# A change to a kernel

A Trainium2 kernel in Tile. Each change is traced through the code before it is run; then its result is given, and at the end why.

## The inputs

From the reference program:

~~~python
D_MODEL = 1024
BATCH = 1
SEQ = 256
DEPTH = 2
N_MIXERS = 2
N_ATTN_LAYERS = (DEPTH + 1) // 2
N_SSD_LAYERS = DEPTH // 2
MEM_LEN = 256
EPS = 1e-6
DA_HEAD_DIM = 64
DA_N_HEADS = D_MODEL // (2 * DA_HEAD_DIM)
DA_QK_WIDTH = DA_N_HEADS * 2 * DA_HEAD_DIM
DA_V_WIDTH = DA_N_HEADS * 2 * DA_HEAD_DIM
DA_IN_WIDTH = 2 * DA_QK_WIDTH + DA_V_WIDTH
Q_BLOCK = 128
ROPE_THETA = 10000.0
SSD_EXPAND = 2
SSD_D_INNER = SSD_EXPAND * D_MODEL
SSD_HEAD_DIM = 64
SSD_N_HEADS = SSD_D_INNER // SSD_HEAD_DIM
SSD_N_GROUPS = 8
SSD_HEADS_PER_GROUP = SSD_N_HEADS // SSD_N_GROUPS
SSD_D_STATE = 128
SSD_CONV_WIDTH = 4
SSD_CONV_DIM = SSD_D_INNER + 2 * SSD_N_GROUPS * SSD_D_STATE
SSD_IN_WIDTH = SSD_D_INNER + SSD_CONV_DIM + SSD_N_HEADS
SSD_CHUNK = 128
XA_N_HEADS = 4
XA_HEAD_DIM = D_MODEL // XA_N_HEADS
FFN_HIDDEN = 2816
kernel_name = "hybrid_diffattn_mamba2_macaron_memxattn"
~~~

The reference program's inputs, by name, type and shape:

~~~text
x: float32 [1, 256, 1024]
mem: float32 [1, 256, 1024]
positions: int32 [1, 256]
ffn1_norm: float32 [2, 1024]
ffn1_w_gate: float32 [2, 1024, 2816]
ffn1_w_up: float32 [2, 1024, 2816]
ffn1_w_down: float32 [2, 2816, 1024]
mix_norm: float32 [2, 1024]
da_w_in: float32 [1, 1024, 3072]
da_lambda_q1: float32 [1, 64]
da_lambda_k1: float32 [1, 64]
da_lambda_q2: float32 [1, 64]
da_lambda_k2: float32 [1, 64]
da_subln: float32 [1, 128]
da_w_out: float32 [1, 1024, 1024]
ssd_w_in: float32 [1, 1024, 6176]
ssd_conv_w: float32 [1, 4, 4096]
ssd_conv_b: float32 [1, 4096]
ssd_dt_bias: float32 [1, 32]
ssd_A_log: float32 [1, 32]
ssd_D: float32 [1, 32]
ssd_gnorm: float32 [1, 2048]
ssd_w_out: float32 [1, 2048, 1024]
xa_norm: float32 [2, 1024]
xa_mem_norm: float32 [2, 1024]
xa_w_q: float32 [2, 1024, 1024]
xa_w_kv: float32 [2, 1024, 2048]
xa_w_o: float32 [2, 1024, 1024]
ffn2_norm: float32 [2, 1024]
ffn2_w_gate: float32 [2, 1024, 2816]
ffn2_w_up: float32 [2, 1024, 2816]
ffn2_w_down: float32 [2, 2816, 1024]
final_norm: float32 [1024]
~~~

## The kernel

This version passes the check below. Parts that the changes do not touch are left out, as marked.

~~~python
from contextlib import ExitStack
import concourse.bass as bass
import concourse.tile as tile
from concourse import mybir
from concourse._compat import with_exitstack
F32 = mybir.dt.float32
F32R = mybir.dt.float32r
BF16 = mybir.dt.bfloat16
I32 = mybir.dt.int32
AF = mybir.ActivationFunctionType
ALU = mybir.AluOpType
AX = mybir.AxisListType
P = 128
S = 256
# ... lines 15 to 18 left out
EPS = 1e-6
AHEAD = 2
T = dict(gate=5.5, hid=3.0, turn=1.3, row=5.0, rot=5.5, probs=(1.0, 4.0, 7.0, 10.0), tp=8.5, heads=4.5, otp=6.5,
         xprobs=5.0, xtp=5.5, xo=3.0, evac=1.5)
TWO_PI = 6.283185307179586
C_ID, C_TRIU, C_MASK, C_INV, C_W = 0, 128, 256, 384, 416
# ... lines 25 to 30 left out
def _pieces(step):
# ... lines 32 to 36 left out
    for _ in range(3):
        c = Fraction(_b12(float(t)))
        out.append(float(c / Fraction(step)))
# ... lines 40 to 42 left out
def trunk(ctx, tc, a, out):
    nc = tc.nc
    const = ctx.enter_context(tc.tile_pool(name="const", bufs=1))
# ... lines 46 to 50 left out
    sm = ctx.enter_context(tc.tile_pool(name="sm", bufs=3))
# ... lines 52 to 59 left out
    def work(name, n=512, dt=F32):
        return wk.tile([P, n], dt, name=name, tag="v" if n <= 256 else "w")
    ident = const.tile([P, P], F32, name="ident")
    nc.scalar.dma_start(ident, a["cst"][:, C_ID:C_ID + P])
    rows0 = const.tile([KT + 1, P], F32, name="rows0")
    nc.scalar.dma_start(rows0, a["rows0"])
    h = [[const.tile([P, 512], F32, name=f"h{t}{c}") for c in range(2)] for t in range(2)]
# ... lines 67 to 72 left out
    cst = const.tile([P, C_W - P], F32, name="cst")
    triu = cst[:, C_TRIU - P:C_TRIU]
    neghalf = const.tile([P, 16], F32, name="neghalf")
    nc.gpsimd.memset(neghalf, -0.5)
    class Pipe:
# ... lines 78 to 80 left out
        def after(self, us, f):
            self.q.append((self.t + us, f))
# ... lines 83 to 89 left out
        def when(self, us, cond, f):
            self.after(us, lambda: f() if cond() else self.when(0.6, cond, f))
# ... lines 92 to 100 left out
    pipe = Pipe()
    units = []
    written = []
    class W:
        def __init__(self, src, k0, nk, c0, n):
            self.src, self.k0, self.nk, self.c0, self.n = src, k0, nk, c0, n
            self.t = None
        def load(self, k=None, nk=None):
# ... lines 109 to 116 left out
            nc.sync.dma_start(self.t[:, k:k + nk, :], self.src[r0:r0 + nk * P, self.c0:self.c0 + self.n]
                              .rearrange("(k p) c -> p k c", p=P))
    class Gran:
        def __init__(self, k0, nk, *parts, eng=None):
            self.k0, self.nk, self.parts, self.eng = k0, nk, parts, eng or nc.vector
            self.hi = None
        def split(self):
# ... lines 124 to 130 left out
            for w, c0, n in self.parts:
                w.load()
                src = w.t[:, self.k0 - w.k0:self.k0 - w.k0 + self.nk, c0:c0 + n]
                hv = self.hi[:, :, o:o + n]
                nc.scalar.copy(hv, src)
                self.eng.tensor_tensor(self.lo[:, :, o:o + n], src, hv.bitcast(F32), op=ALU.subtract)
# ... lines 137 to 143 left out
    def use(gr):
        for g in gr:
            ready(g.at + AHEAD + 1)
            yield g
    def run_units():
        for gs, _ in units:
            for g in gs:
                g.at = len(grans)
                grans.append(g)
# ... lines 153 to 168 left out
    def proj(kind, src, c0, ncol, norm, name, fins, eng=None):
        nk = 2048 // ncol
        ws = [W(src, k, nk, c0, ncol) for k in range(0, KT, nk)]
        for i, fin in enumerate(fins):
            def run(*gr, fin=fin):
                ps = v2(acc(name))
                for g in use(gr):
                    for k in range(g.nk):
                        kt = g.k0 + k
                        xh, xl = pipe.need(norm.x, kt)
                        for j in range(2):
                            js = slice(j * P, (j + 1) * P)
                            flags = (kt == 0 and j == 0, kt == KT - 1 and j == 1)
                            if kind == "a":
                                mm3(ps[:, j, :], g.hi[:, k, js], g.lo[:, k, js], xh, xl, *flags)
                            else:
                                mm3(ps[:, j, :], xh[:, js], xl[:, js], g.hi[:, k, :], g.lo[:, k, :], *flags)
                        pipe.pe(0.72)
                fin(ps)
            units.append(([Gran(k, 4, (ws[k // nk], 256 * i, 256), eng=eng if k and not i else None) for k in (0, 4)], run))
    def wide(parts, norm, name, fin, eng=None, single=False):
        ws = [[W(src, k, 4, c0, n) for k in range(0, KT, 4)] for src, c0, n in parts]
        def run(*gr):
            ps = [acc(name) for _ in range(2)]
            for g in use(gr):
                for k in range(g.nk):
                    kt = g.k0 + k
                    xh, xl = pipe.need(norm.x, kt)
                    if single and kt < 4:
                        for i, (l, r) in enumerate(((xh, g.hi), (xl, g.hi), (xh, g.lo))):
                            for t in range(2):
                                nc.tensor.matmul(ps[t], lhsT=l[:, t * P:(t + 1) * P], rhs=r[:, k, :],
                                                 start=kt == 0 and i == 0, stop=False)
                        pipe.pe(1.36)
                        continue
                    for t in range(2):
                        ts = slice(t * P, (t + 1) * P)
                        mm3(ps[t], xh[:, ts], xl[:, ts], g.hi[:, k, :], g.lo[:, k, :], kt == 0, kt == KT - 1)
                        pipe.pe(0.68)
            fin(ps)
        cut = [(k, 1) for k in range(KT)] if single else ((0, 2), (2, 2), (4, 2), (6, 2))
        units.append(([Gran(k, nk, *((w[k // 4], 0, n) for w, (_, _, n) in zip(ws, parts)),
                            eng=eng if k in ((3, 5) if single else (6,)) else None) for k, nk in cut], run))
    def out_b(src, nkt, lhs, fin, both=False):
        banks = [[], []]
        def run(*gr, half):
            if not banks[half]:
                banks[half] += [acc("out") for _ in range(2)]
            for g in use(gr):
                for k in range(g.nk):
                    kt = g.k0 + k
                    for t in range(2):
                        xh, xl = pipe.need(lhs, kt)
                        ts = slice(t * P, (t + 1) * P)
                        mm3(banks[half][t], xh[:, ts], xl[:, ts], g.hi[:, k, :], g.lo[:, k, :], kt == 0, kt == nkt - 1)
                        pipe.pe(0.68)
                    if kt == nkt - 1:
                        fin(half, banks[half])
        ks = range(0, nkt, 4)
        for half, k0 in ([(c, k) for k in ks for c in range(2)] if both else [(c, k) for c in range(2) for k in ks]):
            nk = min(4, nkt - k0)
            w = W(src, k0, nk, half * 512, 512)
            for k in range(k0, k0 + nk, 2):
                units.append(([Gran(k, 2, (w, 0, 512))], lambda *gr, half=half: run(*gr, half=half)))
    def split_act(dst_hi, dst_lo, src, scale):
        if not isinstance(src, (list, tuple)):
            dst_hi, dst_lo, src, scale = [dst_hi], [dst_lo], [src], [scale]
        for h_, s_, c_ in zip(dst_hi, src, scale):
# ... lines 237 to 245 stand in the diff
    class Norm:
        def __init__(self, gcol, first=False):
            self.g = gcol
            self.first = first
            self.src = h
            self.x = []
            self.ss = sm.tile([P, 16], F32, name="nss", tag="nss")
            self.n = 0
        def square(self, c):
            for t in range(2):
                junk = work("sq")
                nc.scalar.activation(junk, h[t][c], AF.Square, accum_out=self.ss[:, 2 * c + t:2 * c + t + 1])
            self.n += 1
            if self.n == 2:
                s = sm.tile([P, 16], F32, name="nsum", tag="nsum")
                nc.vector.tensor_tensor(s[:, 0:2], self.ss[:, 0:2], self.ss[:, 2:4], op=ALU.add)
                self.col = rpow(s[:, 0:2], 1.0 / D, 2, "rcol")
                if self.first:
                    pipe.after(1.5, self.scaled)
        def scaled(self):
            self.src = [[slot("hn") for _ in range(2)] for _ in range(2)]
            for c in range(2):
                for t in range(2):
                    nc.scalar.activation(self.src[t][c], h[t][c], AF.Copy, scale=self.col[:, t:t + 1])
                pipe.after(1.5 + 1.5 * c, lambda c=c: self.turn(c))
        def flip(self, c, i):
            ps = v2(small_ps("xt"))
            for j in range(2):
                f = (2 * i + j) * P
                for t in range(2):
                    nc.tensor.transpose(ps[:, j, t * P:(t + 1) * P], self.src[t][c][:, f:f + P], ident)
            return ps
        def put(self, k, *pss):
            x = [tuple(xp.tile([P, S], F32R, name=n, tag=n) for n in ("xh", "xl")) for _ in pss]
            split_act([xh for xh, _ in x], [xl for _, xl in x], pss, [self.g[:, k + j:k + j + 1] for j in range(len(pss))])
            self.x += x
        def turn(self, c):
            for i in range(2):
                ps = self.flip(c, i)
                self.put(4 * c + 2 * i, ps[:, 0, :], ps[:, 1, :])
        def add(self, c):
# ... lines 287 to 291 left out
    def v2(t, j=2):
        return t.rearrange("p (j t) -> p j t", j=j)
    def upd(scale, norm):
        def fin(c, ps):
            for t in range(2):
                if scale == 1.0:
                    nc.vector.tensor_tensor(h[t][c], ps[t], h[t][c], op=ALU.add)
                else:
                    nc.vector.scalar_tensor_tensor(h[t][c], ps[t], scale, h[t][c], op0=ALU.mult, op1=ALU.add)
            norm.add(c)
        return fin
    cols0 = const.tile([P, KT + 1], F32, name="cols0")
    def begin(norm):
        nc.scalar.activation(lam, neghalf[:, 0:4], AF.Silu)
# ... lines 306 to 319 left out
        for i in range(2):
            ps = norm.flip(0, i)
            for j in range(2):
                k = 2 * i + j
                norm.put(k, ps[:, j, :])
# ... lines 325 to 327 left out
        def second():
            a = [norm.flip(1, i) for i in range(2)]
            for k in (4, 5, 6, 7):
                norm.put(k, a[k // 2 - 2][:, k % 2, :])
# ... lines 332 to 334 left out
        pipe.after(9.5, lambda: [norm.square(c) for c in range(2)])
        pipe.after(8.0, load_params)
    first_norm = nrm = Norm(cols0)
    pos_i = const.tile([P, 2], I32, name="pos")
    rows12 = slot("rows12")[:, :2 * P].rearrange("p (i c) -> p i c", i=2)
    rowpos = {nm: r for nm, r, _ in _rows()}
    vec = const.tile([P, 96], F32, name="vec")
    dtb, alog, dsk = vec[:, 0:32], vec[:, 32:64], vec[:, 64:96]
# ... lines 343 to 346 left out
    memt = [const.tile([P, S], F32, name=f"mem{j}") for j in range(KT)]
    mcol = const.tile([P, 16], F32, name="mcol")
    mnat = [[None, None], [None, None]]
    cols1 = const.tile([P, P], F32, name="cols1")
    cols2 = const.tile([P, P], F32, name="cols2")
    cossin = const.tile([P, 4, 32], F32, name="cossin")
    cos, sin = cossin[:, 0:2, :], cossin[:, 2:4, :]
    lam = const.tile([P, 4], F32, name="lam")
    mask_bf = const.tile([P, 3 * P], BF16, name="mask_bf")
    id_bf = const.tile([P, P], BF16, name="id_bf")
# ... lines 357 to 365 left out
    def param_cols():
        for src, dst in ((rows12[:, 0, :], cols1), (rows12[:, 1, :], cols2)):
            ps = small_ps("pcol")
            nc.tensor.transpose(ps[:, :P], src, ident)
            nc.vector.tensor_copy(dst, ps[:, :P])
# ... lines 371 to 381 left out
    def mem_prep():
        mss = sm.tile([P, 16], F32, name="mss", tag="mss", bufs=1)
        for t in range(2):
            for c in range(2):
                junk = work("junkm", 512)
                nc.scalar.activation(junk, mnat[t][c], AF.Square, accum_out=mss[:, 2 * c + t:2 * c + t + 1])
        nc.vector.tensor_tensor(mss[:, 4:6], mss[:, 0:2], mss[:, 2:4], op=ALU.add)
        nc.vector.tensor_scalar(mcol[:, 2:4], mss[:, 4:6], 1.0 / D, EPS, op0=ALU.mult, op1=ALU.add)
        nc.gpsimd.tensor_tensor(mcol[:, 0:2], mcol[:, 2:4], neghalf[:, 0:2], op=ALU.pow)
        for t in range(2):
            for c in range(2):
                nc.scalar.activation(mnat[t][c], mnat[t][c], AF.Copy, scale=mcol[:, t:t + 1])
        def turn(j):
# ... lines 395 to 397 left out
            nc.scalar.copy(memt[j], ps[:, :S])
        for j in range(KT):
            pipe.after(6.0 + 1.0 * j, lambda j=j: turn(j))
    def lam_col():
        pr = work("lampr", 128).rearrange("p (c d) -> p c d", c=2)
        l4 = lqk.rearrange("p (c t) d -> p c t d", t=2)
        tc.keep_in_program_order(nc.vector.tensor_tensor(pr, l4[:, :, 0, :], l4[:, :, 1, :], op=ALU.mult))
        nc.vector.tensor_reduce(lam[:, 0:2], pr, axis=AX.X, op=ALU.add)
# ... lines 406 to 409 left out
    def rope_tables():
        def work(name, n):
            return sm.tile([P, 64], F32, name=name, tag=name, bufs=2)
        ang = work("ang", S)
# ... lines 414 to 419 left out
        tot = work("tot", S)
        rest = ang
        first = True
        for step in (2.0 ** 19, 2.0 ** 7, 2.0 ** -5):
            big = 1.5 * 2.0 ** 23 * step
            part = work("part", S)
            v.tensor_scalar(part, rest, big, big, op0=ALU.add, op1=ALU.subtract)
            nr = work("nrest", S)
# ... lines 428 to 430 left out
            f = work("frac", S)
            k = work("whole", S)
            v.tensor_scalar(f, part, c1, None, op0=ALU.mult)
            v.tensor_scalar(k, f, 12582912.0, 12582912.0, op0=ALU.add, op1=ALU.subtract)
            v.tensor_tensor(f, f, k, op=ALU.subtract)
            v.scalar_tensor_tensor(f, part, c2, f, op0=ALU.mult, op1=ALU.add)
            if first:
                v.scalar_tensor_tensor(tot, part, c3, f, op0=ALU.mult, op1=ALU.add)
                first = False
            else:
                v.scalar_tensor_tensor(f, part, c3, f, op0=ALU.mult, op1=ALU.add)
                v.tensor_tensor(tot, tot, f, op=ALU.add)
        v.scalar_tensor_tensor(tot, rest, 1.0 / TWO_PI, tot, op0=ALU.mult, op1=ALU.add)
        k = work("whole2", S)
        v.tensor_scalar(k, tot, 12582912.0, 12582912.0, op0=ALU.add, op1=ALU.subtract)
        v.tensor_tensor(tot, tot, k, op=ALU.subtract)
        neg = work("neg", S)
        v.scalar_tensor_tensor(neg, tot, -1.0, tot, op0=ALU.mult, op1=ALU.max)
        v.tensor_scalar(neg, neg, -1.0, 0.25, op0=ALU.mult, op1=ALU.add)
        v.tensor_scalar(tot, tot, TWO_PI, 3.1415925, op0=ALU.mult, op1=ALU.min)
        v.tensor_scalar(tot, tot, -3.1415925, None, op0=ALU.max)
        nc.scalar.activation(cos.rearrange("p t f -> p (t f)"), neg, AF.Sin, scale=TWO_PI)
        nc.scalar.activation(sin.rearrange("p t f -> p (t f)"), tot, AF.Sin)
    def ffn_hidden(nm, l, norm, extra=None):
        hid = []
        box = {}
        def gated(c, ps, n):
            def run():
                box[c] = [work("gs") for _ in range(2)]
                for t in range(2):
                    nc.scalar.activation(box[c][t][:, :n], ps[t][:, :n], AF.Silu, scale=norm.col[:, t:t + 1])
# ... lines 462 to 469 left out
        def up_fin(c, o=0, n=512):
            def fin(ps):
# ... lines 472 to 474 left out
                for t in range(2):
                    nc.vector.scalar_tensor_tensor(us[t][:, :n], ps[t][:, o:o + n], norm.col[:, t:t + 1], us[t][:, :n],
# ... lines 477 to 482 left out
        def turn(us, n):
            for i in range(0, n // P, 2):
                tp = v2(small_ps("htp"))
# ... lines 486 to 488 left out
                hi = v2(slot("hid_hi", F32R))
                lo = v2(slot("hid_lo", F32R))
                nc.scalar.copy(hi, tp)
                nc.vector.tensor_tensor(lo, tp, hi.bitcast(F32), op=ALU.subtract)
                for j in range(2):
                    hid.append((hi[:, j, :], lo[:, j, :]))
        wg, wu = a[nm + "_w_gate"][l], a[nm + "_w_up"][l]
        first = {} if units else dict(single=True, eng=nc.gpsimd)
        for c in range(HID // 512):
            wide([(wg, c * 512, 512)], norm, "gate", gate_fin(c), **first)
            first = {}
            wide([(wu, c * 512, 512)], norm, "up", up_fin(c))
        c = HID // 512
        wide([(wg, c * 512, 256), (wu, c * 512, 256)], norm, "gateup", up_fin(c, 256, 256))
        return hid
    def ffn(nm, l, norm, nxt, extra=None):
        hid = ffn_hidden(nm, l, norm, extra)
        out_b(a[nm + "_w_down"][l], NHT, hid, upd(0.5, nxt))
    def diff_attention(norm, nxt, kv):
        w_in = a["da_w_in"][0]
# ... lines 509 to 513 left out
        def tables():
            t = const.tile([P, 6, 32], F32, name="cossinr")
            for i in range(2):
                nc.vector.tensor_scalar(t[:, i, :], cos[:, i, :], norm.col[:, i:i + 1], None, op0=ALU.mult)
                nc.vector.tensor_scalar(t[:, 2 + i, :], sin[:, i, :], norm.col[:, i:i + 1], None, op0=ALU.mult)
            nc.vector.tensor_scalar(t[:, 4:6, :], t[:, 2:4, :], -1.0, None, op0=ALU.mult)
            tab["t"] = t
        def rope(ps, key):
            b4 = [P, 8, 2, 32]
            r = "p (h x f) -> p h x f"
            rot = []
            for t in range(2):
# ... lines 526 to 528 left out
                nc.vector.tensor_tensor(t1.rearrange(r, x=2, f=32), x, c.unsqueeze(1).unsqueeze(1).broadcast_to(b4), op=ALU.mult)
                o = t2.rearrange(r, x=2, f=32)
                b3 = [P, 8, 32]
                nc.vector.tensor_tensor(o[:, :, 0, :], x[:, :, 1, :], n.unsqueeze(1).broadcast_to(b3), op=ALU.mult)
                nc.vector.tensor_tensor(o[:, :, 1, :], x[:, :, 0, :], s.unsqueeze(1).broadcast_to(b3), op=ALU.mult)
                nc.gpsimd.tensor_tensor(t1, t1, t2, op=ALU.add)
                rot.append(t1)
            def turn():
                for i in range(2):
                    tp = v2(small_ps("qkt"))
# ... lines 539 to 542 left out
                    q = v2(slot("qk"))
                    nc.scalar.copy(q, tp)
# ... lines 545 to 559 left out
        def probs(c, j):
# ... lines 561 to 571 left out
            for b in range(2):
# ... lines 573 to 576 left out
                p = work("p", 384)
                nc.scalar.activation(p[:, 0:128], s[:, 0:128], AF.Exp, scale=0.125,
                                     bias=st[:, 4 + 2 * b:5 + 2 * b], accum_out=st[:, 8 + 2 * b:9 + 2 * b])
                nc.scalar.activation(p[:, 128:384], s[:, 128:384], AF.Exp, scale=0.125,
                                     bias=st[:, 5 + 2 * b:6 + 2 * b], accum_out=st[:, 9 + 2 * b:10 + 2 * b])
                ps.append(p)
            nc.vector.reciprocal(st[:, 12:16], st[:, 8:12])
            nc.vector.tensor_scalar(st[:, 14:16], st[:, 14:16], nlam, None, op0=ALU.mult)
            for qb, sl in ((0, slice(0, 128)), (1, slice(128, 384))):
                nc.vector.tensor_scalar(ps[0][:, sl], ps[0][:, sl], st[:, 12 + qb:13 + qb], None, op0=ALU.mult)
                nc.vector.scalar_tensor_tensor(ps[0][:, sl], ps[1][:, sl], st[:, 14 + qb:15 + qb], ps[0][:, sl],
                                               op0=ALU.mult, op1=ALU.add)
            def turn():
# ... lines 590 to 592 left out
                at = slot("at")[:, :384]
                nc.scalar.copy(at, tp[:, 0:384])
                ats[2 * c + j] = at
            pipe.after(T["tp"], turn)
        def v_fin(c0):
            def fin(pv):
                for c in range(c0, c0 + 2):
                    v = v2(slot("v"))
                    cs = slice((c - c0) * 256, (c - c0 + 1) * 256)
                    for t in range(2):
                        nc.scalar.activation(v[:, t, :], pv[t][:, cs], AF.Copy, scale=norm.col[:, t:t + 1])
                    pipe.when(T["heads"] + 1.5 * (c - c0), lambda c=c: {2 * c, 2 * c + 1} <= ats.keys(), lambda c=c, v=v: heads(c, v))
# ... lines 605 to 607 left out
        def heads(c, v):
            po = acc("po").rearrange("p (j q e) -> p j q e", j=2, q=2)
            for j in range(2):
                at = ats[2 * c + j]
                vs = v[:, :, j * P:(j + 1) * P]
                nc.tensor.matmul(po[:, j, 0, :], lhsT=at[:, 0:128], rhs=vs[:, 0, :], start=j == 0, stop=False)
                nc.tensor.matmul(po[:, j, 1, :], lhsT=at[:, 128:256], rhs=vs[:, 0, :], start=False, stop=False)
                nc.tensor.matmul(po[:, j, 1, :], lhsT=at[:, 256:384], rhs=vs[:, 1, :], start=False, stop=j == 1)
            ss = sm.tile([P, 16], F32, name="ss", tag="ss")
            pof = po.rearrange("p j q e -> p (j q) e")
            for i in range(4):
                junk = work("junk", S)
                nc.scalar.activation(junk[:, :P], pof[:, i, :], AF.Square, accum_out=ss[:, i:i + 1])
            rc = rpow(ss[:, 0:4], 1.0 / P, 4, "orc")
            on = work("on").rearrange("p (i e) -> p i e", i=4)
            nc.vector.tensor_tensor(on, pof, rc[:, 0:4].unsqueeze(2).broadcast_to([P, 4, P]), op=ALU.mult)
            def turn():
# ... lines 625 to 630 left out
                for j in range(2):
                    ot[2 * c + j] = (hi[:, j * S:(j + 1) * S], lo[:, j * S:(j + 1) * S])
            pipe.after(T["otp"], turn)
        for c in range(2):
            wide([(w_in, c * 512, 512)], norm, "q", proj_fin(("q", c)))
            wide([(w_in, 1024 + c * 512, 512)], norm, "k", proj_fin(("k", c)))
        for c in range(2):
            wide([(w_in, 2048 + c * 512, 512)], norm, "v", v_fin(2 * c))
        kv.k_units(kv.k_split, cs=(0,))
        out_b(a["da_w_out"][0], KT, ot, upd(1.0, nxt), both=True)
    def split2(src, name):
        hi = v2(slot(name + "_hi", F32R))
        lo = v2(slot(name + "_lo", F32R))
        nc.scalar.copy(hi, src)
        nc.vector.tensor_tensor(lo, src, hi.bitcast(F32), op=ALU.subtract)
        return hi, lo
    class MemKV:
# ... lines 648 to 655 left out
        def prep(self):
            self.x.clear()
            for j in range(KT):
                if j % 2 == 0:
                    mh, ml = slot("mh", F32R), slot("ml", F32R)
                xh, xl = (m[:, j % 2 * S:(j % 2 + 1) * S] for m in (mh, ml))
                split_act(xh, xl, memt[j], self.g[:, j:j + 1])
                self.x.append((xh, xl))
        def k_units(self, then=None, cs=(0, 2)):
            def fin(c):
                def run(ps):
# ... lines 667 to 670 left out
                    k = v2(slot("mk"))
                    pipe.after(T["evac"], lambda: nc.scalar.copy(k, ps))
                    self.k[c] = k
                return run
            for c in cs:
                proj("a", a["xa_w_kv"][self.l], c * 256, 512, self, "mk", [fin(c), fin(c + 1)])
    def cross_attention(l, norm, kv, nxt):
# ... lines 678 to 680 left out
        def q_fin(c):
            def fin(ps):
# ... lines 683 to 686 left out
                if not sq:
                    sq.append(sm.tile([P, 16], F32, name="xsq", tag="xsq", bufs=2))
                    nc.vector.tensor_scalar(sq[0][:, 0:2], norm.col[:, 0:2], 0.0625, None, op0=ALU.mult)
# ... lines 690 to 692 left out
        def probs(c, q):
            sc = v2(acc("xs"))
# ... lines 695 to 702 left out
            p = v2(work("xp"))
            for qb in range(2):
                nc.scalar.activation(p[:, qb, :], sc[:, qb, :], AF.Exp, scale=sq[0][:, qb:qb + 1],
                                     bias=st[:, 2 + qb:3 + qb], accum_out=st[:, 4 + qb:5 + qb])
# ... lines 707 to 709 left out
            def turn():
                tp = v2(small_ps("xtp"))
# ... lines 712 to 715 left out
            pipe.after(T["xtp"], turn)
        def v_fin(c0):
            def fin(ps):
                vs = {c: (v2(slot("mv_hi", F32R)), v2(slot("mv_lo", F32R))) for c in (c0, c0 + 1)}
                def part(c, t):
                    return ps[t][:, (c - c0) * 256:(c - c0 + 1) * 256]
                for t in range(2):
                    for c in vs:
                        nc.scalar.copy(vs[c][0][:, t, :], part(c, t))
                    for c in vs:
                        nc.vector.tensor_tensor(vs[c][1][:, t, :], part(c, t), vs[c][0][:, t, :].bitcast(F32), op=ALU.subtract)
                for c, (vh, vl) in vs.items():
                    pipe.when(T["xo"] + 1.0 * (c - c0), lambda c=c: c in pts, head(c, vh, vl))
            return fin
        def head(c, vh, vl):
            def run():
                po = v2(acc("xo"))
                for e in range(2):
                    for m in range(2):
                        es = slice(e * P, (e + 1) * P)
                        mm3(po[:, e, :], vh[:, m, es], vl[:, m, es], pts[c][0][:, m, :], pts[c][1][:, m, :],
                            e == 0 and m == 0, e == 1 and m == 1)
                hi, lo = split2(po, "xo")
                for e in range(2):
                    ot[2 * c + e] = (hi[:, e, :], lo[:, e, :])
            return run
        if l == 0:
            kv.k_units(kv.k_split, cs=(2,))
        for c in (0, 2):
            proj("a", a["xa_w_q"][l], c * 256, 512, norm, "xq", [q_fin(c), q_fin(c + 1)])
        for c in (0, 2):
            wide([(a["xa_w_kv"][l], 1024 + c * 256, 512)], kv, "mv", v_fin(c))
        out_b(a["xa_w_o"][l], KT, ot, upd(1.0, nxt), both=True)
    def ssd(norm, nxt, kv):
        w_in = a["ssd_w_in"][0]
        gn = cols1[:, rowpos["ssd_gnorm"]:rowpos["ssd_gnorm"] + 16]
        cb_ = cols1[:, rowpos["ssd_conv_b"]:rowpos["ssd_conv_b"] + 32]
        d32 = [P, 2, 32]
        dt = const.tile(d32, F32, name="dt")
        av = const.tile(d32, F32, name="av")
# ... lines 756 to 761 stand in the diff
        yt = [None] * 16
        S_ = [{} for _ in range(8)]
        evac = T["evac"]
        def z0_dt_unit():
            w, w2 = W(w_in, 0, KT, 0, 256), W(w_in, 0, KT, 6144, 32)
            def run(*gr):
                ps = [acc("zdt")[:, :288] for _ in range(2)]
                for g in use(gr):
                    for k in range(g.nk):
                        kt = g.k0 + k
                        for t in range(2):
                            xh, xl = pipe.need(norm.x, kt)
                            mm3(ps[t], xh[:, t * P:(t + 1) * P], xl[:, t * P:(t + 1) * P],
                                g.hi[:, k, :], g.lo[:, k, :], kt == 0, kt == KT - 1)
                            pipe.pe(0.4)
                def then():
                    zs0 = v2(slot("zs"))
                    for t in range(2):
                        nc.scalar.copy(zs0[:, t, :], ps[t][:, 0:256])
                    held.append(zs0)
                    dt_steps([p[:, 256:288] for p in ps])
                pipe.after(evac, then)
            units.append(([Gran(k, n, (w, 0, 256), (w2, 0, 32)) for k, n in ((0, 3), (3, 3), (6, 2))], run))
        def dt_steps(pd):
            xd = const.tile(d32, F32, name="dtx")
            u = const.tile(d32, F32, name="dtu")
            s = const.tile(d32, F32, name="dts")
            s2 = const.tile(d32, F32, name="dts2")
            nega = const.tile([P, 32], F32, name="nega")
            for t in range(2):
                v.tensor_tensor(xd[:, t, :], pd[t], dtb, op=ALU.add)
            v.scalar_tensor_tensor(u, xd, -1.0, xd, op0=ALU.mult, op1=ALU.min)
            nc.scalar.activation(nega, alog, AF.Exp)
            def second():
                nc.scalar.activation(u, u, AF.Exp)
                pipe.after(1.0, third)
            def third():
                v.tensor_scalar(s, u, 2.0, None, op0=ALU.add)
                v.reciprocal(s, s)
                v.tensor_tensor(s, s, u, op=ALU.mult)
                v.tensor_tensor(s2, s, s, op=ALU.mult)
                v.tensor_scalar(dt, s2, 2.0 / 17, None, op0=ALU.mult)
                for c in (15, 13, 11, 9, 7, 5, 3):
                    v.scalar_tensor_tensor(dt, dt, 2.0 / c, s2, op0=ALU.add, op1=ALU.mult)
# ... lines 806 to 811 stand in the diff
            pa = small_ps("acs")
            nc.tensor.matmul(pa[:, 0:64], lhsT=triu, rhs=av.rearrange("p t h -> p (t h)"), start=True, stop=False)
            nc.tensor.matmul(pa[:, 64:96], lhsT=triu[:, P - 1:P].broadcast_to([P, P]), rhs=av[:, 0, :],
                             start=False, stop=True)
            pt = small_ps("acst")
            for c in range(2):
                nc.tensor.matmul(pt[0:32, c * P:(c + 1) * P], lhsT=av[:, c, :], rhs=triu, start=c == 0, stop=c == 1)
            def out_of_psum():
                acst = const.tile([32, 2, P], F32, name="acst")
                v.tensor_copy(acst, pt[0:32, 0:2 * P].rearrange("p (c l) -> p c l", c=2))
                v.tensor_copy(acs, pa[:, 0:64].rearrange("p (t h) -> p t h", t=2))
                v.tensor_tensor(dte, pa[:, 64:96], acs[:, 0, :], op=ALU.subtract)
                scr = dram.tile([32, 2, P], F32, name="scr")
                nc.sync.dma_start(scr, acst)
                def exps():
                    nc.scalar.activation(eacs, acs[:, 1, :], AF.Exp)
                    nc.scalar.activation(dte, dte, AF.Exp)
                pipe.after(1.5, exps)
                def spread(g):
                    for c in range(2):
# ... lines 832 to 842 stand in the diff
            for r in range(4):
                i = 4 * g + r
                nc.scalar.activation(e[:, r, :], e[:, r, :], AF.Relu, scale=-1.0, bias=acs[:, c, i:i + 1])
        def decay2(g):
            for c in range(2):
                nc.scalar.activation(E[g, c], E[g, c], AF.Exp, scale=-1.0)
        def conv(ps, ch, name, wait):
            o = v2(slot(name))
            def tap(k, j):
# ... lines 852 to 858 stand in the diff
                for k in (2, 1, 0):
# ... lines 860 to 871 stand in the diff
            return t.unsqueeze(2).broadcast_to([P, 4, 64])
# ... lines 873 to 884 stand in the diff
            hs = slice(4 * g, 4 * g + 4)
            s = S_[g]
            def xs_fin(ps):
# ... lines 888 to 900 stand in the diff
                tb = small_ps("tb")
                nc.tensor.transpose(tb[:, 0:P], s["b"][:, 0:P], ident)
                pcb = small_ps("pcb").rearrange("p (c l) -> p c l", l=P)
                for c in range(2):
                    cs = slice(c * P, (c + 1) * P)
# ... lines 906 to 914 stand in the diff
            def turn_x():
                tx = v2(small_ps("tx"))
                for t in range(2):
                    for j in range(2):
                        nc.tensor.transpose(tx[:, t, j * P:(j + 1) * P], s["xs"][:, j, t * P:(t + 1) * P], ident)
                def go():
                    xn = v2(slot("xn"))
                    nc.scalar.copy(xn, tx)
                    xd = v2(slot("xd"))
                    r24 = "p t (r e) -> p t r e"
                    bh = [P, 2, 4, 64]
                    nc.gpsimd.tensor_tensor(xd.rearrange(r24, r=4), xn.rearrange(r24, r=4),
                                            dt[:, :, hs].unsqueeze(3).broadcast_to(bh), op=ALU.mult)
# ... lines 928 to 936 stand in the diff
                nc.tensor.matmul(pst, lhsT=s["bn"], rhs=s["xe"], start=True, stop=True)
                py = v2(acc("py"))
                for c in range(2):
                    for r in range(4):
                        e = slice(r * 64, (r + 1) * 64)
                        nc.tensor.matmul(py[:, c, e], lhsT=E[g, c][:, r, :], rhs=s["xd"][:, c, e],
                                         start=c == 0 and r == 0, stop=c == 1 and r == 3)
                def go():
                    s["st"] = work("state", S)
                    nc.scalar.copy(s["st"], pst)
                    s["y"] = v2(slot("y"))
                    v.tensor_tensor(s["y"], py, s["xn"], op=ALU.add)
                    pipe.when(2.5, lambda: "zs" in s, state)
                pipe.after(evac, go)
            def state():
                pof = small_ps("pof")[:, :S]
                nc.tensor.matmul(pof, lhsT=s["c"][:, P:2 * P], rhs=s["st"], start=True, stop=True)
                y = s["y"]
                ss = sm.tile([P, 16], F32, name="yss", tag="ss")
# ... lines 956 to 962 stand in the diff
                    for t in range(2):
                        junk = work("junk", S)
                        nc.scalar.activation(junk, y[:, t, :], AF.Square, accum_out=ss[:, t:t + 1])
                def scale():
                    for t in range(2):
# ... lines 968 to 974 stand in the diff
                ty = v2(small_ps("ty"))
                for j in range(2):
                    for t in range(2):
                        nc.tensor.transpose(ty[:, j, t * P:(t + 1) * P], s["y"][:, t, j * P:(j + 1) * P], ident)
                def go():
                    hi = v2(slot("y_hi", F32R))
                    lo = v2(slot("y_lo", F32R))
                    js = range(2)
                    split_act([hi[:, j, :] for j in js], [lo[:, j, :] for j in js], [ty[:, j, :] for j in js],
                              [gn[:, 2 * g + j:2 * g + j + 1] for j in js])
                    for j in js:
                        yt[2 * g + j] = (hi[:, j, :], lo[:, j, :])
                pipe.after(0.7, go)
            crosses[g] = cross
            return xs_fin, z_fin
        written.append(len(units))
        kv.k_units(cs=(0,))
        z0_dt_unit()
        kv.k_units(cs=(2,))
        for i in range(4):
# ... lines 995 to 1006 stand in the diff
        y = h
        fn = []
        fss = sm.tile([P, 16], F32, name="fss", tag="fss", bufs=1)
        def final_gain():
            for c in range(2):
                fn.append(slot("fn"))
                nc.gpsimd.dma_start(fn[c], a["vec"][352 + c * 512:352 + (c + 1) * 512].partition_broadcast(P))
        hid = ffn_hidden("ffn2", 1, norm, {4: final_gain})
        def mms(o, t, g, k, cs, kt, stop):
            xh, xl = pipe.need(hid, kt)
            ts = slice(t * P, (t + 1) * P)
            mm3(o, xh[:, ts], xl[:, ts], g.hi[:, k, cs], g.lo[:, k, cs], kt == 0, stop)
            pipe.pe(0.68 * (cs.stop - cs.start) / 512)
        def evac(o, t, q):
            yv = y[t][q // 2][:, q % 2 * 256:q % 2 * 256 + 256]
            nc.vector.scalar_tensor_tensor(yv, o, 0.5, yv, op0=ALU.mult, op1=ALU.add)
            junk = work("junk", S)
            nc.vector.scalar_tensor_tensor(junk, yv, 1.0, yv, op0=ALU.mult, op1=ALU.mult,
                                           accum_out=fss[:, 4 * t + q:4 * t + q + 1])
            if q == 2:
                nc.vector.tensor_reduce(fss[:, 8 + t:9 + t], fss[:, 4 * t:4 * t + 3], axis=AX.X, op=ALU.add)
                nc.vector.tensor_scalar(fss[:, 8 + t:9 + t], fss[:, 8 + t:9 + t], 1.0 / D, EPS,
                                        op0=ALU.mult, op1=ALU.add)
            rc = fss[:, 12 + t:13 + t]
            if q == 3:
                nc.vector.scalar_tensor_tensor(fss[:, 10 + t:11 + t], fss[:, 4 * t + 3:4 * t + 4], 1.0 / D,
                                               fss[:, 8 + t:9 + t], op0=ALU.mult, op1=ALU.add)
                nc.gpsimd.tensor_tensor(rc, fss[:, 10 + t:11 + t], neghalf[:, 0:1], op=ALU.pow)
            gain = fn[q // 2][:, q % 2 * 256:q % 2 * 256 + 256]
            if q < 3:
                nc.vector.tensor_tensor(yv, yv, gain, op=ALU.mult)
                return
            cols = out[0, t * P:(t + 1) * P, :].rearrange("p (q c) -> p q c", q=4)
            quarter = [y[t][i // 2][:, i % 2 * 256:i % 2 * 256 + 256] for i in range(4)]
            nc.vector.scalar_tensor_tensor(yv, yv, rc, gain, op0=ALU.mult, op1=ALU.mult)
            nc.sync.dma_start(cols[:, 3, :], yv)
            for i in (0, 1):
                nc.scalar.activation(quarter[i], quarter[i], AF.Copy, scale=rc)
                nc.scalar.dma_start(cols[:, i, :], quarter[i])
            nc.vector.tensor_scalar(quarter[2], quarter[2], rc, None, op0=ALU.mult)
            nc.sync.dma_start(cols[:, 2, :], quarter[2])
        for half in range(2):
            banks = {}
            def run(*gr, half=half, banks=banks):
                ready(gr[-1].at + AHEAD)
                last_ = gr[-1].k0 + gr[-1].nk == NHT
                keys = [(0, 0, 512)] + ([(1, 0, 256), (1, 256, 512)] if half else [(1, 0, 512)])
                for t, c0, c1 in keys:
# ... lines 1055 to 1061 left out
                    if last_:
                        for q in range((c1 - c0) // 256):
                            evac(b[:, q * 256:(q + 1) * 256], t, 2 * half + c0 // 256 + q)
            cuts = [4, 4, 4, 4, 6] if half else [4, 4, 4, 4, 4, 2]
            k0 = 0
            for nk in cuts:
                ws = {k: W(a["ffn2_w_down"][1], k, min(4, k0 + nk - k), half * 512, 512) for k in range(k0, k0 + nk, 4)}
                units.append(([Gran(k, 2, (ws[k0 + (k - k0) // 4 * 4], 0, 512)) for k in range(k0, k0 + nk, 2)], run))
# ... lines 1070 to 1087 left out
def _rows():
    out, r = [], 0
    for nm, n in (("ffn1_norm", 16), ("mix_norm", 16), ("xa_norm", 16), ("xa_mem_norm", 16), ("ffn2_norm", 16),
                  ("ssd_gnorm", 16), ("ssd_conv_b", 32), ("ssd_conv_w", 128)):
        out.append((nm, r, n))
# ... lines 1093 to 1115 left out
def kernel(**inputs):
# ... lines 1117 to 1123 left out
    out = nc.dram_tensor("out_0_dram", (1, S, D), F32, kind="ExternalOutput").ap()
# ... lines 1125 to 1128 left out
~~~

## The check

Each version is built for the chip and then run in the instruction-level simulator with its race detector on. The run must end, and the outputs must be finite and agree with the reference within bounds. A version can fail by a data race, a semaphore race, a deadlock, NaN or inf, wrong values, a read of memory that it has not written, or a refusal by the build. The simulator fills memory that was never written with NaN and refuses most reads of bytes that still belong to an earlier tile. Tile gives a tile its slot at its first write; tiles of one tag take their slots in the order in which the code first writes them, while other ready work may be reordered; a deadlock over slots is found when the kernel is built. The race detector takes semaphore waits and drains, with what follows from them, as order. Queue order serves between TensorE's matmuls and transposes, except in the row-tile case below; on another engine it does not order a compute instruction's write after an earlier compute instruction's read, whatever the distance. It also counts as data races, when nothing orders them, two engines on one PSUM bank and 32-partition quadrant, reads included; two matmuls from different row tiles of one tiling mode into one bank and quadrant; and two Pool instructions in which different Q7 cores both read or both write the same 16 partitions, the cores being counted from each operand's start partition. A wait on an engine's compute instruction covers its earlier compute instructions. Most reads of SBUF or PSUM bytes last written under another tensor's name are refused, padding included.

## Change 1, to the kernel above

~~~diff
--- before.py
+++ after.py
@@ -237,9 +237,9 @@
             nc.scalar.activation(h_, s_, AF.Copy, scale=c_)
         for h_, l_, s_, c_ in zip(dst_hi, dst_lo, src, scale):
             nc.vector.scalar_tensor_tensor(l_, s_, c_, h_.bitcast(F32), op0=ALU.mult, op1=ALU.subtract)
-    def rpow(src, scale, n, name):
+    def rpow(src, scale, n, name, eps=EPS):
         m = sm.tile([P, 16], F32, name="msq", tag="msq")
-        nc.vector.tensor_scalar(m[:, :n], src, scale, EPS, op0=ALU.mult, op1=ALU.add)
+        nc.vector.tensor_scalar(m[:, :n], src, scale, eps, op0=ALU.mult, op1=ALU.add)
         c = sm.tile([P, 16], F32, name=name, tag=name)
         nc.gpsimd.tensor_tensor(c[:, :n], m[:, :n], neghalf[:, :n], op=ALU.pow)
         return c
@@ -756,6 +756,7 @@
         acs = const.tile(d32, F32, name="acs")
         eacs = const.tile([P, 32], F32, name="eacs")
         dte = const.tile([P, 32], F32, name="dte")
+        dskh = const.tile([P, 32], F32, name="dskh")
         E = {}
         held = []
         v = nc.vector
@@ -806,6 +807,8 @@
                 v.scalar_tensor_tensor(dt, dt, 2.0, s, op0=ALU.add, op1=ALU.mult)
                 v.scalar_tensor_tensor(dt, xd, 0.0, dt, op0=ALU.max, op1=ALU.add)
                 v.scalar_tensor_tensor(av, dt, -1.0, nega.unsqueeze(1).broadcast_to(d32), op0=ALU.mult, op1=ALU.mult)
+                v.tensor_scalar(dt, dt, 0.5, None, op0=ALU.mult)
+                v.tensor_scalar(dskh, dsk, 0.5, None, op0=ALU.mult)
                 pipe.after(5.0, sums)
             pipe.after(1.0, second)
         def sums():
@@ -832,11 +835,11 @@
                         E[g, c] = slot("E").rearrange("p (r l) -> p r l", r=4)
                         nc.sync.dma_start(E[g, c], scr[4 * g:4 * g + 4, c, :].partition_broadcast(P))
                 for g in range(8):
-                    pipe.after(0.5 if g < 4 else 24.0 + 7.0 * (g - 4), lambda g=g: spread(g))
+                    at = 45.0 * (g // 2) + (0.0, 6.0 if g == 7 else 20.0)[g % 2]
+                    pipe.after(max(0.5, at - 18.0), lambda g=g: spread(g))
                     for c in range(2):
-                        i = 2 * g + c
-                        pipe.after(6.0 + 1.3 * i if g < 4 else 33.0 + 4.0 * (i - 8), lambda g=g, c=c: decay(g, c))
-                    pipe.after((14.0, 16.0, 33.5, 36.0, 67.5, 70.0, 72.5, 75.0)[g], lambda g=g: decay2(g))
+                        pipe.after(max(6.0, at - 6.0) + 1.5 * c, lambda g=g, c=c: decay(g, c))
+                    pipe.after(max(9.0, at - 2.0), lambda g=g: decay2(g))
             pipe.after(0.7, out_of_psum)
         def decay(g, c):
             e = E[g, c]
@@ -852,7 +855,8 @@
                 return cols2[:, k * 32 + ch[j]:k * 32 + ch[j] + 1]
             def taps():
                 for j in range(2):
-                    nc.scalar.activation(o[:, j, :], ps[:, j, :], AF.Copy, scale=tap(3, j))
+                    nc.scalar.activation(o[:, j, :], ps[:, j, :], AF.Identity, scale=tap(3, j),
+                                         bias=cb_[:, ch[j]:ch[j] + 1])
                 for j in range(2):
                     pipe.after(1.5 * j, lambda j=j: others(j))
             def others(j):
@@ -860,12 +864,20 @@
                     d = 3 - k
                     v.scalar_tensor_tensor(o[:, j, d:], ps[:, j, :S - d], tap(k, j), o[:, j, d:],
                                            op0=ALU.mult, op1=ALU.add)
-            def silu():
-                for j in range(2):
-                    nc.scalar.activation(o[:, j, :], o[:, j, :], AF.Silu, bias=cb_[:, ch[j]:ch[j] + 1])
             pipe.after(evac, taps)
-            pipe.after(wait, silu)
+            pipe.after(wait, lambda: silu2(o, o, o, v))
             return o
+        def silu2(dst, src, keep, eng):
+            th = work("th")
+            if isinstance(src, list):
+                for t in range(2):
+                    nc.scalar.activation(th[:, t * S:(t + 1) * S], src[t], AF.Tanh, scale=0.5)
+                for t in range(2):
+                    v.scalar_tensor_tensor(dst[:, t, :], th[:, t * S:(t + 1) * S], 1.0, src[t], op0=ALU.add, op1=ALU.mult)
+            else:
+                th = v2(th)
+                nc.scalar.activation(th, src, AF.Tanh, scale=0.5)
+                eng.scalar_tensor_tensor(dst, th, 1.0, keep, op0=ALU.add, op1=ALU.mult)
         def r4(t):
             return t.rearrange("p (r e) -> p r e", r=4)
         def b4(t):
@@ -873,12 +885,12 @@
         def bc_fin(i, which):
             def fin(ps):
                 ch = (16 if which == "b" else 24) + 2 * i
-                t = conv(ps, (ch, ch + 1), which, 12.3 if which == "b" else 6.7)
+                t = conv(ps, (ch, ch + 1), which, 6.5)
                 for j in range(2):
                     g = 2 * i + j
                     S_[g][which] = t[:, j, :]
                     if which == "c":
-                        pipe.after(10.0 + 2.5 * j, crosses[g])
+                        pipe.after(10.0 + (6.0 if i == 3 else 18.0) * j, crosses[g])
             return fin
         crosses = {}
         def group(g):
@@ -888,13 +900,12 @@
                 s["xs"] = conv(ps, (2 * g, 2 * g + 1), "xs", 6.5)
                 if g == 0:
                     s["zs"] = held.pop()
-                    pipe.after(6.5, lambda: nc.scalar.activation(s["zs"], s["zs"], AF.Silu))
+                    pipe.after(1.0, lambda: silu2(s["zs"], s["zs"], s["zs"], v))
                 pipe.after(9.5, turn_x)
             def z_fin(ps):
                 zs = v2(slot("zs"))
                 def go():
-                    for t in range(2):
-                        nc.scalar.activation(zs[:, t, :], ps[t], AF.Silu)
+                    silu2(zs, ps, None, v)
                     s["zs"] = zs
                 pipe.after(evac, go)
             def cross():
@@ -906,9 +917,10 @@
                     nc.tensor.matmul(pcb[:, c, :], lhsT=s["b"][:, cs], rhs=s["c"][:, cs], start=c == 0, stop=c == 1)
                 def go():
                     s["bn"] = work("bn", P)
-                    nc.scalar.copy(s["bn"], tb[:, 0:P])
+                    nc.scalar.mul(s["bn"], tb[:, 0:P], 0.5)
                     cbm = work("cbm", S).rearrange("p (c l) -> p c l", c=2)
-                    v.tensor_tensor(cbm, pcb[:, 0:2, :], triu.unsqueeze(1).broadcast_to([P, 2, P]), op=ALU.mult)
+                    v.scalar_tensor_tensor(cbm, pcb[:, 0:2, :], 0.25, triu.unsqueeze(1).broadcast_to([P, 2, P]),
+                                           op0=ALU.mult, op1=ALU.mult)
                     for c in range(2):
                         v.tensor_tensor(E[g, c], E[g, c], cbm[:, c, :].unsqueeze(1).broadcast_to([P, 4, P]), op=ALU.mult)
                 pipe.after(evac, go)
@@ -928,9 +940,9 @@
                     xe = work("xe", S)
                     nc.gpsimd.tensor_tensor(r4(xe), r4(xd[:, 0, :]), b4(dte[:, hs]), op=ALU.mult)
                     nc.gpsimd.tensor_tensor(xn.rearrange(r24, r=4), xn.rearrange(r24, r=4),
-                                            dsk[:, hs].unsqueeze(1).unsqueeze(3).broadcast_to(bh), op=ALU.mult)
+                                            dskh[:, hs].unsqueeze(1).unsqueeze(3).broadcast_to(bh), op=ALU.mult)
                     s.update(xn=xn, xd=xd, xe=xe)
-                    pipe.after(8.5, inner)
+                    pipe.when(8.5, lambda: "bn" in s, inner)
                 pipe.after(evac, go)
             def inner():
                 pst = small_ps("pst")[:, :S]
@@ -956,7 +968,7 @@
                 rc = []
                 def gate():
                     yo = work("yo", S)
-                    v.tensor_tensor(r4(yo), r4(pof), b4(eacs[:, hs]), op=ALU.mult)
+                    v.scalar_tensor_tensor(r4(yo), r4(pof), 0.5, b4(eacs[:, hs]), op0=ALU.mult, op1=ALU.mult)
                     v.tensor_tensor(y[:, 1, :], y[:, 1, :], yo, op=ALU.add)
                     v.tensor_tensor(y, y, s["zs"], op=ALU.mult)
                 def square():
@@ -968,7 +980,7 @@
                         nc.scalar.activation(y[:, t, :], y[:, t, :], AF.Copy, scale=rc[0][:, t:t + 1])
                 pipe.after(evac, gate)
                 pipe.after(evac + 4.5, square)
-                pipe.after(evac + 7.0, lambda: rc.append(rpow(ss[:, 0:2], 1.0 / 256, 2, "yrc")))
+                pipe.after(evac + 7.0, lambda: rc.append(rpow(ss[:, 0:2], 1.0 / 256, 2, "yrc", 4 * EPS)))
                 pipe.after(evac + 10.0, scale)
                 pipe.after(evac + 13.0, turn_y)
             def turn_y():
@@ -995,12 +1007,18 @@
             fx, fz = zip(group(2 * i), group(2 * i + 1))
             proj("a", w_in, 4096 + 256 * i, 256, norm, "b", [bc_fin(i, "b")])
             proj("a", w_in, 5120 + 256 * i, 256, norm, "c", [bc_fin(i, "c")])
-            proj("a", w_in, 2048 + 512 * i, 512, norm, "xs", fx)
+            def xs(j):
+                proj("a", w_in, 2048 + 512 * i + 256 * j, 256, norm, "xs", [fx[j]])
+            xs(0)
+            if i == 3:
+                xs(1)
             if i == 0:
                 proj("b", w_in, 256, 256, norm, "z", [lambda ps, f=fz[1]: f([ps[:, t, :] for t in range(2)])])
             else:
                 wide([(w_in, 512 * i, 512)], norm, "z",
                      lambda ps, fz=fz: [f([p[:, j * 256:(j + 1) * 256] for p in ps]) for j, f in enumerate(fz)])
+            if i < 3:
+                xs(1)
         out_b(a["ssd_w_out"][0], 16, yt, upd(1.0, nxt), both=True)
         written.append(len(units))
     def last(norm):
~~~

### Trace

1. Hunks, in the diff's order.
   - `rpow` gains `eps=EPS`.
   - New const tile `dskh` [128, 32].
   - `third`: after `av`, `dt` is halved in place and `dskh = 0.5*dsk`.
   - `out_of_psum`: new trace-time delays for `spread`, `decay`, `decay2` (slots `E[g, c]`).
   - `conv`: the bias moves into the tap-3 activation; `silu` becomes `silu2`, which adds a `th` work tile (tag "w").
   - `bc_fin`: waits become 6.5; `crosses[g]` is delayed by 10 + 18j, or 10 + 6j for i = 3.
   - `z_fin` and the held `zs` use `silu2`.
   - `cross`: `bn` times 0.5, `cbm` times 0.25.
   - `dskh` in `turn_x`; `inner` behind `pipe.when`; 0.5 in `gate`; `4 * EPS` in `yrc`.
   - The xs projection is cut in two, and z goes between the halves for i < 3.

2. Is the algebra sound? `silu2` gives (tanh(x/2)+1)·x = 2·silu(x), so xs, b, c and z all carry 2. `xd = xn*dt` has 2·0.5 = 1. `xn*dskh` has 1. `bn` has 2·0.5 = 1. `cbm` has 4·0.25 = 1. `pof` carries the 2 of c, and `gate` applies 0.5. `y` then carries the 2 of z: the mean square is 4 times as large, and `4 * EPS` makes the sum 4(m+eps), whose power -0.5 returns the factor 1/2. `av` is written from `dt` before the halving, so the decay sums keep the full dt. The factors close.

3. Operands. `AF.Identity` with `scale=tap(3, j)` and a [128,1] bias computes scale·in + bias, the affine that the Trainium skill's ScalarE page gives. The shifted taps then add only to columns d and up, so each column gets the bias once. In `silu2` the list branch reads `th` from SBUF and `src[t]` from PSUM: one PSUM tensor input, as the PSUM page allows. The other branch writes `dst` over `keep` at identical addresses elementwise, and `th` is read only after the activation wrote all 512 columns.

4. `dskh` is written in `third`, before `sums`, and first read in `turn_x`'s `go`, much later. `dsk` lies in the same `vec` tile as `dtb`, which `dt_steps` reads earlier; its load is left out. Nothing suspicious is printed.

5. xs cut: `nk = 2048 // 256 = 8`, so one W with k 0..7 and granules (0,4) and (4,4), columns 0..255. This is the shape that b and c already use. The columns are 2048+512i+256j; each `fx[j]` gets its own.

6. Does `inner` have its data? `bn` is set in `cross`'s `go`, and the two `E[g, c]` products are traced in that same call, so `"bn" in s` implies both are written. That covers cross before inner, but not `decay2` before cross.

7. The order `spread`, `decay`, `decay2`, then `E *= cbm` rests on delays alone: `go` in `cross` contains no test of E's state. Tile keeps whatever order the code traces for conflicting accesses to one tile, as these are, so the clock must be followed. Printed increments: a 256-column projection costs 8·0.72 = 5.76; a `wide` of 512 costs 16·0.68 = 10.88. Lines of `Pipe` are left out; a cross-check comes from the old numbers. Old b wait 12.3 and c wait 6.7 differ by 5.6, about one projection. Old z Silu for i = 1 falls at 66.5 by this clock, and the old `decay2` entry just after is 67.5; for i = 0 it falls at 32.6 and the entry is 33.5. The clock fits the printed increments with no large hidden cost.

8. Base. With T0 the end of the dt unit, `out_of_psum` is at 1.5+1+1+5+0.7 = T0+9.2. `kv.k_units(cs=(2,))` ends at T0+11.5. For i = 0, b ends at 17.3, c at 23.0, xs(0) 28.8, z 34.6, xs(1) 40.3. Later trips last 4·5.76+10.88 = 33.9, so c ends at 51.9 (i=1), 85.8 (i=2), 119.7 (i=3). In either order of xs and z the trip length is the same.

9. First trip, times relative to `out_of_psum`. `cross(0)` at 23.0+10-9.2 = 23.8, `go` 25.3; `decay2(0)` at max(9,-2) = 9. g = 1: `go` 43.3 against `decay2` 18. Both in order.

10. Middle trips. g = 2: `at` = 45, `decay2` 43, `go` 54.2. g = 3: `at` = 65, `decay2` 63, `go` 72.2. Order holds with shrinking margin, 16 down to 9. g = 4: `at` = 90, `decay2` 88, `go` 88.1: a tie. g = 5: `at` = 110, `decay` 104 and 105.5, `decay2` 108, `go` 85.8+28+1.5-9.2 = 106.1, so the product precedes the Exp.

11. Last trip. g = 6: `at` = 135, `spread` 117, `decay` 129 and 130.5, `decay2` 133; `cross` at 120.5, `go` 122. The product is applied to the raw broadcast of `scr`, then `decay` applies Relu with `acs` and `decay2` Exp. g = 7: `at` = 141, `spread` 123, `decay` 135 and 136.5, `decay2` 139; `cross` 126.5, `go` 128. Same inversion. Rounding of the delays to projection ticks shifts the base later by one or two units, which delays the decays further and makes this worse.

12. Does that still run to a number? `E[6, c]` exists at `go` (117 before 122), so no missing key. `inner(6)` is at 125.5+9.5+1.5+8.5-9.2 = 135.8, after `decay2` at 133; the slots are written in full and ordered by Tile. The result exp(-relu(acs - raw·cbm)) lies in 0 to 1, finite. The causal mask, which lived in `cbm` times triu, no longer zeroes the masked entries. For g = 5, exp(-(relu·cbm)) gives 1 on masked entries and could grow where `cbm` is negative; overflow depends on inputs not printed.

13. Slots. E tiles are now first written later and fewer are live together early on, while `th` adds short-lived "w" tiles. Pool sizes are left out, so no total can be formed; no printed line builds a cycle.

14. Weighing. The algebra and operands close. The new decay schedule advances 45 per pair while the printed clock advances 33.9, so groups 6 and 7 clearly, and 5 probably, multiply by `cbm` before the decay is formed. That would give finite but wrong decay matrices and break the mask. Inf from group 5 is the lesser possibility. The uncertainty is the unprinted body of `Pipe`: a clock nearer 45 per pair would let the version pass.

Verdict before the run: it gives wrong values (chance of passing: 40 in 100).

### Result

The version produced NaN or inf.

~~~text
NonfiniteError: dt.float32@E_8163_set:[[512, 128], [1, 512]]_acted has 191 nonfinite elements, 0.29144287109375%
~~~

## Trying a fix

Steps 10 to 12 found it: `E_8163_set` is an `E[g, c]` tile, and 191 nonfinite results fit group 5, or tied group 4, where `AF.Exp` receives relu times a negative `cbm`. The `45.0` pitch is at fault. A repair needs the 34 pitch and an explicit gate before `crosses[g]`.

~~~diff
--- before.py
+++ after.py
@@ -836,5 +836,5 @@
                         nc.sync.dma_start(E[g, c], scr[4 * g:4 * g + 4, c, :].partition_broadcast(P))
                 for g in range(8):
-                    at = 45.0 * (g // 2) + (0.0, 6.0 if g == 7 else 20.0)[g % 2]
+                    at = 34.0 * (g // 2) + (0.0, 6.0 if g == 7 else 20.0)[g % 2]
                     pipe.after(max(0.5, at - 18.0), lambda g=g: spread(g))
                     for c in range(2):
@@ -850,4 +850,5 @@
             for c in range(2):
                 nc.scalar.activation(E[g, c], E[g, c], AF.Exp, scale=-1.0)
+            S_[g]["decayed"] = True
         def conv(ps, ch, name, wait):
             o = v2(slot(name))
@@ -891,5 +892,5 @@
                     S_[g][which] = t[:, j, :]
                     if which == "c":
-                        pipe.after(10.0 + (6.0 if i == 3 else 18.0) * j, crosses[g])
+                        pipe.when(10.0 + (6.0 if i == 3 else 18.0) * j, lambda g=g: "decayed" in S_[g], crosses[g])
             return fin
         crosses = {}
~~~

With a pitch of 34, `decay2` for groups 4 to 7 falls at 66, 86, 100 and 106, against products at 88, 106, 122 and 128. The gate enforces that order whatever the clock, before `tb` and `pcb` take PSUM. Groups 2 to 7 take their E slots earlier than in the failing version, still later than in the passing kernel. A slot deadlock or a second hidden fault remains possible, but less likely than a pass. Chance of passing: 77 in 100.

The patched version passed the check.

The pass bears out that the order of the product against the decay steps was the fault; the patched version was not run on a chip. The patch cures it. It keeps the paired schedule but fills the E slots of groups 2 to 7 sooner. "A repair needs the 34 pitch and an explicit gate" is too strong: by the trace's clock either gives the order of product and `decay2`, and no run tested one alone. That clock is a count made with lines of `Pipe` left out, and the message names no group, so group 5 or 4 as the tile that overflowed is inferred. `decay` before `decay2` still rests on delays.

## Why change 1 failed

Traced order is the data order, a rule of the code, so Tile keeps whichever order the delays produce. Before the change the table of `decay2` times put every Exp at least 11 before its product on the trace's clock. A product traced before `decay` stays finite, since Relu follows it; only one between the two steps can overflow. A chip would compute the same wrong values (not run).

The trace in hindsight. Step 14 went wrong; the times and the mechanism were already on the page. Step 12 left the growth at "overflow depends on inputs not printed", and step 14 ranked inf as "the lesser possibility".

It was assumed that groups 6 and 7, with the clearer inversion, decide the first failure. Group 5's Exp comes at 108, before their products at 122 and 128, and Relu keeps those two finite, to show only in the final comparison.

The printed code also favoured overflow: the Relu value is a difference of cumulative sums over up to 128 positions, multiplied by a signed product of b and c over 128 states, across 65536 entries per tile, about half of them unmasked. By the trace's clock group 5's product falls 2.1 after the first Relu, 0.6 after the second and 1.9 before the Exp, which is the one place where it can overflow.

Step 10's margin, "16 down to 9", is miscounted: groups 0 to 3 have 16.3, 25.3, 11.2 and 9.2, though the order holds there.

To carry over. When delays alone order in-place steps on a tile, place each later multiply against every step of the chain, because a signed product slipped in just before an Exp can overflow, while one slipped in before the Relu only gives wrong values. Rank the two faults by when the simulator meets them.
